# Reworked reciprocal square root helper: GpSimd power seed, one Newton step, and a new constant tile in the base pool

A Trainium2 kernel in Tile, reviewed for correctness before it was run.

## The reference

~~~python
import math
import jax, jax.numpy as jnp
from jax import lax
import numpy as np
D_MODEL = 1024
BATCH = 1
SEQ = 256
DEPTH = 2
N_MIXERS = 2
N_GLA_LAYERS = (DEPTH + 1) // 2
N_SB_LAYERS = DEPTH // 2
D_FF = 2816
EPS = 1e-6
GLA_HEADS = 4
GLA_DK = D_MODEL // 2
GLA_DV = D_MODEL
GLA_HK = GLA_DK // GLA_HEADS
GLA_HV = GLA_DV // GLA_HEADS
GLA_GATE_RANK = 16
GLA_GATE_TAU = 16.0
GLA_CHUNK = 64
GLA_IN_COLS = GLA_DK + GLA_DK + GLA_DV + GLA_DV + GLA_GATE_RANK
SB_HEADS = 16
SB_HD = D_MODEL // SB_HEADS
SB_QBLOCK = 128
SB_IN_COLS = 3 * D_MODEL
def rmsnorm(x, g):
    xf = x.astype(jnp.float32)
    y = xf * lax.rsqrt(jnp.mean(xf * xf, axis=-1, keepdims=True) + EPS)
    return (y * g.astype(jnp.float32)).astype(x.dtype)
def swiglu(h, w_gate, w_up, w_down):
    return (jax.nn.silu(h @ w_gate) * (h @ w_up)) @ w_down
def gla_mixer(h, w_in, w_gk2, b_gk, o_norm, w_out):
    B, S, _ = h.shape
    nc = S // GLA_CHUNK
    proj = h @ w_in
    q, k, v, g, gk_lr = jnp.split(
        proj, [GLA_DK, 2 * GLA_DK, 2 * GLA_DK + GLA_DV, 2 * GLA_DK + 2 * GLA_DV], axis=-1)
    log_a = jax.nn.log_sigmoid((gk_lr @ w_gk2 + b_gk).astype(jnp.float32)) / GLA_GATE_TAU
    def to_chunks(t, d):
        return t.astype(jnp.float32).reshape(B, nc, GLA_CHUNK, GLA_HEADS, d).transpose(1, 0, 3, 2, 4)
    qc = to_chunks(q, GLA_HK) * (GLA_HK ** -0.5)
    kc = to_chunks(k, GLA_HK)
    vc = to_chunks(v, GLA_HV)
    bc = jnp.cumsum(to_chunks(log_a, GLA_HK), axis=3)
    causal = jnp.tril(jnp.ones((GLA_CHUNK, GLA_CHUNK), dtype=bool))
    def step(state, inp):
        q_t, k_t, v_t, b_t = inp
        o_inter = jnp.einsum('bhtk,bhkv->bhtv', q_t * jnp.exp(b_t), state)
        diff = b_t[:, :, :, None, :] - b_t[:, :, None, :, :]
        decay = jnp.exp(jnp.where(causal[:, :, None], diff, -jnp.inf))
        scores = jnp.einsum('bhtk,bhtsk,bhsk->bhts', q_t, decay, k_t)
        o_intra = jnp.einsum('bhts,bhsv->bhtv', scores, v_t)
        b_last = b_t[:, :, -1, :]
        k_dec = k_t * jnp.exp(b_last[:, :, None, :] - b_t)
        state = jnp.exp(b_last)[..., None] * state + jnp.einsum('bhsk,bhsv->bhkv', k_dec, v_t)
        return state, o_inter + o_intra
    state0 = jnp.zeros((B, GLA_HEADS, GLA_HK, GLA_HV), jnp.float32)
    _, o = lax.scan(step, state0, (qc, kc, vc, bc))
    o = o.transpose(1, 0, 3, 2, 4).reshape(B, S, GLA_HEADS, GLA_HV)
    o = rmsnorm(o, o_norm).reshape(B, S, GLA_DV)
    o = o.astype(h.dtype) * jax.nn.silu(g)
    return o @ w_out
def sb_mixer(h, w_in, w_out):
    B, S, _ = h.shape
    nb = S // SB_QBLOCK
    q, k, v = jnp.split(h @ w_in, 3, axis=-1)
    def heads(t):
        return t.reshape(B, S, SB_HEADS, SB_HD).transpose(0, 2, 1, 3)
    q, k, v = heads(q), heads(k), heads(v)
    q_blocks = q.reshape(B, SB_HEADS, nb, SB_QBLOCK, SB_HD).transpose(2, 0, 1, 3, 4)
    s_pos = jnp.arange(S)
    scale = 1.0 / math.sqrt(SB_HD)
    def block(args):
        idx, q_blk = args
        z = jnp.einsum('bhtd,bhsd->bhts', q_blk, k).astype(jnp.float32) * scale
        t_pos = idx * SB_QBLOCK + jnp.arange(SB_QBLOCK)
        mask = s_pos[None, :] < t_pos[:, None]
        sp = jnp.where(mask, jax.nn.softplus(z), 0.0)
        rem = lax.cumsum(sp, axis=3, reverse=True) - sp
        weights = jnp.where(mask, jnp.exp(jax.nn.log_sigmoid(z) - rem), 0.0)
        return jnp.einsum('bhts,bhsd->bhtd', weights.astype(v.dtype), v)
    o = lax.map(block, (jnp.arange(nb), q_blocks))
    o = o.transpose(1, 0, 3, 2, 4).reshape(B, S, D_MODEL)
    return o @ w_out
def first_inputs(seed: int = 0) -> dict:
    key = jax.random.key(seed)
    ks = jax.random.split(key, 24)
    f32 = jnp.float32
    def nrm(k, shape, fan_in, gain=1.0):
        return jax.random.normal(k, shape, f32) * (gain * fan_in ** -0.5)
    def gain(k, shape):
        return 1.0 + 0.02 * jax.random.normal(k, shape, f32)
    return {
        "x": jax.random.normal(ks[0], (BATCH, SEQ, D_MODEL), f32),
        "ffn1_norm": gain(ks[1], (DEPTH, D_MODEL)),
        "ffn1_w_gate": nrm(ks[2], (DEPTH, D_MODEL, D_FF), D_MODEL),
        "ffn1_w_up": nrm(ks[3], (DEPTH, D_MODEL, D_FF), D_MODEL),
        "ffn1_w_down": nrm(ks[4], (DEPTH, D_FF, D_MODEL), D_FF),
        "mix_norm": gain(ks[5], (DEPTH, D_MODEL)),
        "ffn2_norm": gain(ks[6], (DEPTH, D_MODEL)),
        "ffn2_w_gate": nrm(ks[7], (DEPTH, D_MODEL, D_FF), D_MODEL),
        "ffn2_w_up": nrm(ks[8], (DEPTH, D_MODEL, D_FF), D_MODEL),
        "ffn2_w_down": nrm(ks[9], (DEPTH, D_FF, D_MODEL), D_FF),
        "gla_w_in": nrm(ks[10], (N_GLA_LAYERS, D_MODEL, GLA_IN_COLS), D_MODEL),
        "gla_w_gk2": nrm(ks[11], (N_GLA_LAYERS, GLA_GATE_RANK, GLA_DK), GLA_GATE_RANK),
        "gla_b_gk": 0.1 * jax.random.normal(ks[12], (N_GLA_LAYERS, GLA_DK), f32),
        "gla_o_norm": gain(ks[13], (N_GLA_LAYERS, GLA_HV)),
        "gla_w_out": nrm(ks[14], (N_GLA_LAYERS, GLA_DV, D_MODEL), GLA_DV),
        "sb_w_in": nrm(ks[15], (N_SB_LAYERS, D_MODEL, SB_IN_COLS), D_MODEL),
        "sb_w_out": nrm(ks[16], (N_SB_LAYERS, D_MODEL, D_MODEL), D_MODEL),
        "final_norm": gain(ks[17], (D_MODEL,)),
    }
def first_block(x, ffn1_norm, ffn1_w_gate, ffn1_w_up, ffn1_w_down, mix_norm,
              ffn2_norm, ffn2_w_gate, ffn2_w_up, ffn2_w_down,
              gla_w_in, gla_w_gk2, gla_b_gk, gla_o_norm, gla_w_out,
              sb_w_in, sb_w_out, final_norm):
    for i in range(DEPTH):
        x = x + 0.5 * swiglu(rmsnorm(x, ffn1_norm[i]), ffn1_w_gate[i], ffn1_w_up[i], ffn1_w_down[i])
        h = rmsnorm(x, mix_norm[i])
        j = i // N_MIXERS
        if i % N_MIXERS == 0:
            y = gla_mixer(h, gla_w_in[j], gla_w_gk2[j], gla_b_gk[j], gla_o_norm[j], gla_w_out[j])
        else:
            y = sb_mixer(h, sb_w_in[j], sb_w_out[j])
        x = x + y.astype(x.dtype)
        x = x + 0.5 * swiglu(rmsnorm(x, ffn2_norm[i]), ffn2_w_gate[i], ffn2_w_up[i], ffn2_w_down[i])
    return rmsnorm(x, final_norm)
DEPTH_2 = 1
D_MIX = D_MODEL
D_CONV = D_MIX // 2
D_ATTN = D_MIX - D_CONV
CONV_WIDTH = 3
CONV_GROUPS = 8
HEAD_DIM = 64
V_DIM = 2 * HEAD_DIM
N_HEADS = D_ATTN // V_DIM
Q_WIDTH = N_HEADS * 2 * HEAD_DIM
D_IN = 3 * D_CONV + 2 * Q_WIDTH + N_HEADS * V_DIM
Q_BLOCK = 128
N_EXPERT_GROUPS = 4
EXPERTS_PER_GROUP = 8
TOP_K = 2
D_EXPERT = D_MODEL // 2
def rms_norm(x, g):
    xf = x.astype(jnp.float32)
    y = xf * lax.rsqrt(jnp.mean(xf * xf, axis=-1, keepdims=True) + EPS)
    return (y * g.astype(jnp.float32)).astype(x.dtype)
def lambda_init(layer_idx):
    return 0.8 - 0.6 * math.exp(-0.3 * layer_idx)
def causal_depthwise_conv(u, w):
    K = w.shape[0]
    S = u.shape[1]
    up = jnp.pad(u, ((0, 0), (K - 1, 0), (0, 0)))
    y = up[:, 0:S, :] * w[0]
    for k in range(1, K):
        y = y + up[:, k:k + S, :] * w[k]
    return y
def short_conv_group(xc, b_gate, c_gate, conv_w, conv_out_g):
    y = b_gate * causal_depthwise_conv(c_gate * xc, conv_w)
    Bsz, S, _ = y.shape
    yg = y.reshape(Bsz, S, CONV_GROUPS, D_CONV // CONV_GROUPS)
    yg = rms_norm(yg, jnp.ones((D_CONV // CONV_GROUPS,), y.dtype))
    return yg.reshape(Bsz, S, D_CONV) * conv_out_g.astype(y.dtype)
def diff_attention_group(q, k, v, q_norm_g, k_norm_g, lq1, lk1, lq2, lk2, subln_g, lam_init):
    Bsz, S, _ = q.shape
    q = rms_norm(q.reshape(Bsz, S, N_HEADS, 2, HEAD_DIM), q_norm_g) * (HEAD_DIM ** -0.5)
    k = rms_norm(k.reshape(Bsz, S, N_HEADS, 2, HEAD_DIM), k_norm_g)
    v = v.reshape(Bsz, S, N_HEADS, V_DIM)
    qT = q.transpose(0, 2, 3, 1, 4)
    kT = k.transpose(0, 2, 3, 1, 4)
    vT = v.transpose(0, 2, 1, 3)
    lam = (jnp.exp(jnp.sum(lq1.astype(jnp.float32) * lk1.astype(jnp.float32)))
           - jnp.exp(jnp.sum(lq2.astype(jnp.float32) * lk2.astype(jnp.float32)))
           + lam_init)
    key_pos = jnp.arange(S)
    n_blocks = S // Q_BLOCK
    def one_block(i):
        start = i * Q_BLOCK
        qb = lax.dynamic_slice_in_dim(qT, start, Q_BLOCK, axis=3)
        s = jnp.einsum('bhcqd,bhckd->bhcqk', qb, kT).astype(jnp.float32)
        q_pos = start + jnp.arange(Q_BLOCK)
        mask = key_pos[None, :] <= q_pos[:, None]
        s = jnp.where(mask, s, -jnp.inf)
        p = jax.nn.softmax(s, axis=-1)
        a = (p[:, :, 0] - lam * p[:, :, 1]).astype(vT.dtype)
        return jnp.einsum('bhqk,bhkv->bqhv', a, vT)
    out = lax.map(one_block, jnp.arange(n_blocks))
    out = out.transpose(1, 0, 2, 3, 4).reshape(Bsz, S, N_HEADS, V_DIM)
    out = rms_norm(out, subln_g) * (1.0 - lam_init)
    return out.reshape(Bsz, S, D_ATTN)
def hierarchical_moe(h, w_router_group, w_router_expert, w_gate, w_up, w_down):
    T = h.shape[0]
    G, E = N_EXPERT_GROUPS, EXPERTS_PER_GROUP
    p_group = jax.nn.softmax(jnp.einsum('td,dg->tg', h, w_router_group).astype(jnp.float32), axis=-1)
    g_idx = jnp.argmax(p_group, axis=-1)
    g_gate = jnp.max(p_group, axis=-1)
    logits_e = jnp.einsum('td,de->te', h, w_router_expert).astype(jnp.float32).reshape(T, G, E)
    logits_sel = jnp.take_along_axis(logits_e, g_idx[:, None, None], axis=1)[:, 0]
    top_vals, top_idx = lax.top_k(logits_sel, TOP_K)
    top_w = jax.nn.softmax(top_vals, axis=-1)
    exp_w = jnp.sum(jax.nn.one_hot(top_idx, E, dtype=jnp.float32) * top_w[..., None], axis=1)
    comb = (jax.nn.one_hot(g_idx, G, dtype=jnp.float32)[:, :, None]
            * exp_w[:, None, :] * g_gate[:, None, None]).astype(h.dtype)
    y = jnp.zeros_like(h)
    for g in range(G):
        hg = jnp.einsum('td,edf->tef', h, w_gate[g])
        hu = jnp.einsum('td,edf->tef', h, w_up[g])
        act = jax.nn.silu(hg) * hu * comb[:, g, :, None]
        y = y + jnp.einsum('tef,efd->td', act, w_down[g])
    return y
def second_inputs(seed: int = 0) -> dict:
    key = jax.random.key(seed)
    ks = jax.random.split(key, 20)
    f32 = jnp.float32
    G, E, F = N_EXPERT_GROUPS, EXPERTS_PER_GROUP, D_EXPERT
    def nrm(k, shape, scale):
        return jax.random.normal(k, shape, f32) * scale
    return {
        "x": nrm(ks[0], (BATCH, SEQ, D_MODEL), 1.0),
        "attn_norm_g": 1.0 + nrm(ks[1], (DEPTH_2, D_MODEL), 0.02),
        "w_in": nrm(ks[2], (DEPTH_2, D_MODEL, D_IN), D_MODEL ** -0.5),
        "conv_w": nrm(ks[3], (DEPTH_2, CONV_WIDTH, D_CONV), CONV_WIDTH ** -0.5),
        "conv_out_g": 1.0 + nrm(ks[4], (DEPTH_2, D_CONV), 0.02),
        "q_norm_g": 1.0 + nrm(ks[5], (DEPTH_2, HEAD_DIM), 0.02),
        "k_norm_g": 1.0 + nrm(ks[6], (DEPTH_2, HEAD_DIM), 0.02),
        "lambda_q1": nrm(ks[7], (DEPTH_2, HEAD_DIM), 0.1),
        "lambda_k1": nrm(ks[8], (DEPTH_2, HEAD_DIM), 0.1),
        "lambda_q2": nrm(ks[9], (DEPTH_2, HEAD_DIM), 0.1),
        "lambda_k2": nrm(ks[10], (DEPTH_2, HEAD_DIM), 0.1),
        "attn_subln_g": 1.0 + nrm(ks[11], (DEPTH_2, V_DIM), 0.02),
        "w_out": nrm(ks[12], (DEPTH_2, D_MIX, D_MODEL), D_MIX ** -0.5),
        "ffn_norm_g": 1.0 + nrm(ks[13], (DEPTH_2, D_MODEL), 0.02),
        "w_router_group": nrm(ks[14], (DEPTH_2, D_MODEL, G), D_MODEL ** -0.5),
        "w_router_expert": nrm(ks[15], (DEPTH_2, D_MODEL, G * E), D_MODEL ** -0.5),
        "w_exp_gate": nrm(ks[16], (DEPTH_2, G, E, D_MODEL, F), D_MODEL ** -0.5),
        "w_exp_up": nrm(ks[17], (DEPTH_2, G, E, D_MODEL, F), D_MODEL ** -0.5),
        "w_exp_down": nrm(ks[18], (DEPTH_2, G, E, F, D_MODEL), F ** -0.5),
    }
def second_block(x, attn_norm_g, w_in, conv_w, conv_out_g, q_norm_g, k_norm_g,
              lambda_q1, lambda_k1, lambda_q2, lambda_k2, attn_subln_g, w_out,
              ffn_norm_g, w_router_group, w_router_expert, w_exp_gate, w_exp_up, w_exp_down):
    Bsz, S, D = x.shape
    split_points = [D_CONV, 2 * D_CONV, 3 * D_CONV,
                    3 * D_CONV + Q_WIDTH, 3 * D_CONV + 2 * Q_WIDTH]
    h = x
    for l in range(DEPTH_2):
        lam_init = lambda_init(l)
        hn = rms_norm(h, attn_norm_g[l])
        proj = jnp.einsum('bsd,de->bse', hn, w_in[l])
        xc, b_gate, c_gate, q, k, v = jnp.split(proj, split_points, axis=-1)
        y_conv = short_conv_group(xc, b_gate, c_gate, conv_w[l], conv_out_g[l])
        y_attn = diff_attention_group(q, k, v, q_norm_g[l], k_norm_g[l],
                                      lambda_q1[l], lambda_k1[l], lambda_q2[l], lambda_k2[l],
                                      attn_subln_g[l], lam_init)
        mix = jnp.concatenate([y_conv, y_attn], axis=-1)
        h = h + jnp.einsum('bse,ed->bsd', mix, w_out[l])
        hn2 = rms_norm(h, ffn_norm_g[l]).reshape(Bsz * S, D)
        y_ffn = hierarchical_moe(hn2, w_router_group[l], w_router_expert[l],
                                 w_exp_gate[l], w_exp_up[l], w_exp_down[l])
        h = h + y_ffn.reshape(Bsz, S, D)
    return h
def setup_inputs(seed=0):
    out = dict(first_inputs(seed))
    for name, value in second_inputs(seed + 1).items():
        if name != "x":
            out[name + "_2"] = value
    return out
def reference(
    x, ffn1_norm, ffn1_w_gate, ffn1_w_up, ffn1_w_down, mix_norm, ffn2_norm, ffn2_w_gate,
    ffn2_w_up, ffn2_w_down, gla_w_in, gla_w_gk2, gla_b_gk, gla_o_norm, gla_w_out, sb_w_in,
    sb_w_out, final_norm, attn_norm_g_2, w_in_2, conv_w_2, conv_out_g_2, q_norm_g_2, k_norm_g_2,
    lambda_q1_2, lambda_k1_2, lambda_q2_2, lambda_k2_2, attn_subln_g_2, w_out_2, ffn_norm_g_2,
    w_router_group_2, w_router_expert_2, w_exp_gate_2, w_exp_up_2, w_exp_down_2,
):
    x = first_block(
        x, ffn1_norm, ffn1_w_gate, ffn1_w_up, ffn1_w_down, mix_norm, ffn2_norm, ffn2_w_gate,
        ffn2_w_up, ffn2_w_down, gla_w_in, gla_w_gk2, gla_b_gk, gla_o_norm, gla_w_out, sb_w_in,
        sb_w_out, final_norm,
    )
    return second_block(
        x, attn_norm_g_2, w_in_2, conv_w_2, conv_out_g_2, q_norm_g_2, k_norm_g_2, lambda_q1_2,
        lambda_k1_2, lambda_q2_2, lambda_k2_2, attn_subln_g_2, w_out_2, ffn_norm_g_2,
        w_router_group_2, w_router_expert_2, w_exp_gate_2, w_exp_up_2, w_exp_down_2,
    )
_drawn_inputs = setup_inputs
def setup_inputs(seed=0):
    import zlib
    import numpy as np
    out = dict(_drawn_inputs(seed))
    spreads = {}
    factors = {'conv_out_g_2': 12.511,
     'q_norm_g_2': 4.094,
     'k_norm_g_2': 4.936,
     'lambda_k2_2': 3.907,
     'attn_subln_g_2': 13.408,
     'lambda_q1_2': 2.948,
     'ffn_norm_g_2': 5.352}
    for name, (base, spread) in spreads.items():
        noise = np.random.default_rng([zlib.crc32(name.encode()), seed]).standard_normal(out[name].shape)
        drawn = base * np.exp(spread * noise) if base else spread * noise
        out[name] = __import__('jax').numpy.asarray(drawn.astype(out[name].dtype))
    for name, factor in factors.items():
        out[name] = (out[name] * factor).astype(out[name].dtype)
    return out
~~~

## The kernel before

This version passed the check below.

Parts that the change does not touch are left out, as marked.

~~~python
import math
from contextlib import ExitStack
import numpy as np
import concourse.bass as bass
import concourse.tile as tile
from concourse import mybir
F32 = mybir.dt.float32
F32R = mybir.dt.float32r
BF16 = mybir.dt.bfloat16
I32 = mybir.dt.int32
U8 = mybir.dt.uint8
AF = mybir.ActivationFunctionType
OP = mybir.AluOpType
AX = mybir.AxisListType
P = 128
T = 256
D = 1024
ND = D // P
DFF = 2816
NF = DFF // P
EPS = 1e-6
TW = 2048
NE = 32
GAP = 104
SCRATCH = 2048
EXTRA = 2
SL = 32
CAP = 32
LAM_INIT = 0.8 - 0.6 * math.exp(-0.3 * 0)
def weight_plan():
    plan = []
    def ffn(which, l):
        for j in range(NF // 2 + 1):
            if j < NF // 2:
                plan.append(("gu", which, l, 2 * j))
                plan.append(("gu", which, l, 2 * j + 1))
            if j > 0:
                plan.append(("dn", which, l, j - 1))
    def cols(name, l, lo, hi):
        for c in range(lo, hi, 256):
            plan.append(("col", name, l, c))
    ffn("ffn1", 0)
    cols("gla_w_in", 0, 0, 3072)
    cols("gla_w_out", 0, 0, 1024)
    ffn("ffn2", 0)
    ffn("ffn1", 1)
    for g in range(4):
        for s in range(3):
            cols("sb_w_in", 0, s * 1024 + g * 256, s * 1024 + g * 256 + 256)
    cols("sb_w_out", 0, 0, 1024)
    ffn("ffn2", 1)
    for s in (3, 4):
        cols("w_in_2", 0, s * 512, s * 512 + 512)
    for g in range(2):
        for s in (0, 2, 1):
            cols("w_in_2", 0, s * 512 + g * 256, s * 512 + g * 256 + 256)
    cols("w_in_2", 0, 2560, 3072)
    cols("w_out_2", 0, 0, 1024)
    for e in range(NE):
        for j in range(4):
            plan.append(("gx", "w_exp", e, j))
        for j in range(2):
            plan.append(("dx", "w_exp", e, j))
    return plan
def pack_weights(inp, plan):
    out = np.empty((len(plan), P, TW), np.float32)
    for n, (kind, name, l, j) in enumerate(plan):
        if kind == "gu":
            o = out[n].reshape(P, ND, 2, P)
            for s, part in enumerate(("_w_gate", "_w_up")):
                w = inp[name + part][l][:, j * P:(j + 1) * P]
                o[:, :, s, :] = w.reshape(ND, P, P).transpose(1, 0, 2)
        elif kind == "dn":
            w = inp[name + "_w_down"][l][j * 256:(j + 1) * 256]
            out[n].reshape(P, 2, D)[:] = w.reshape(2, P, D).transpose(1, 0, 2)
        elif kind == "col":
            w = inp[name][l][:, j:j + 256]
            out[n].reshape(P, ND, 256)[:] = w.reshape(ND, P, 256).transpose(1, 0, 2)
        elif kind == "gx":
            o = out[n].reshape(P, 2, 2, 512)
            for s, part in enumerate(("_gate_2", "_up_2")):
                w = inp[name + part][0][l // 8, l % 8][j * 256:(j + 1) * 256]
                o[:, :, s, :] = w.reshape(2, P, 512).transpose(1, 0, 2)
        else:
# ... lines 85 to 89 left out
SMALL = [("ffn1_norm", 16), ("mix_norm", 16), ("ffn2_norm", 16), ("final_norm", 8), ("attn_norm_g_2", 8),
# ... lines 91 to 118 left out
CONST = [("ident", P), ("ntri", P), ("before", P), ("negs", P), ("negc", P), ("half", 2),
# ... lines 120 to 155 left out
class Feed:
    RING = 4
# ... lines 158 to 163 left out
    def part(self, name, dtype):
        if name in self.first:
            return self.first.pop(name)
        return self.pool.tile([P, TW], dtype, name=name, tag=name, bufs=self.RING)
    def add(self, tiles):
        self.free += tiles
        self.load()
# ... lines 171 to 179 left out
    def load_pieces(self, between):
# ... lines 181 to 183 left out
        for i, load in enumerate(between):
            if load is not None:
                load()
            self.nc.sync.dma_start(out=r[:, i * w:(i + 1) * w], in_=src[:, i * w:(i + 1) * w])
        self.raw[self.nl] = r
        self.nl += 1
    def split_pieces(self, n):
        i = self.ns
        r = self.raw.pop(i)
        hi, lo = self.other.pop(i) if i in self.other else (self.part("whi", F32R), self.part("wlo", F32R))
        self.cut[i] = (hi, lo)
        self.ns += 1
        w = TW // n
        for j in range(n):
            o = slice(j * w, (j + 1) * w)
            self.nc.scalar.activation(hi[:, o], r[:, o], AF.Copy)
            if n == 1:
                yield
            self.nc.vector.tensor_sub(lo[:, o], r[:, o], hi[:, o].bitcast(F32))
            if j == n - 1 and i >= self.M - self.RING:
                self.free.append(self.part("raw", F32))
            yield
    def split_to(self, n):
        while self.ns < min(n, self.M):
            self.load()
            for _ in self.split_pieces(1):
                pass
        self.load()
    def halves(self):
        self.load()
        parts = self.split_pieces(1)
        next(parts)
        yield
        next(parts)
        self.load()
        yield
    def take(self, key):
        assert self.plan[self.at] == key, (self.plan[self.at], key)
        i = self.at
        self.at += 1
        if i >= self.M:
            return self.raw.pop(i)
        self.split_to(i + 1)
        return self.cut.pop(i)
    def done(self):
        self.add([self.part("whi", F32), self.part("wlo", F32)])
    def ahead(self, n=None):
        self.split_to(self.at + (self.RING - 1 if n is None else n))
def body(ctx, tc, xin, small, cst, masks, groups, wts, out):
    nc = tc.nc
    PS = bass.MemoryType.PSUM
    plan = weight_plan()
    soff, swid = small_offsets()
    coff, cwid = const_offsets()
    base = ctx.enter_context(tc.tile_pool(name="base", bufs=1))
    psum = ctx.enter_context(tc.tile_pool(name="psum", bufs=4, space=PS))
    ctx.enter_context(tc.manual_schedule())
    mm = nc.tensor.matmul
    xT = base.tile([P, ND, T], F32, name="xT")
    sm = base.tile([P, swid], F32, name="sm")
    ct = base.tile([P, cwid], F32, name="ct")
    parts = {n: base.tile([P, TW], d, name=n, tag=n, bufs=Feed.RING) for n, d in (("raw", F32), ("whi", F32R),
                                                                                   ("wlo", F32R))}
    g0 = base.tile([P, ND], F32, name="g0")
    ones = base.tile([P, 2], F32, name="ones")
    rt = base.tile([P, 2], F32, name="rt")
    for n in ("nv2", "ny2", "nt2"):
        base.tile([P, 2], F32, name=n, tag=n, bufs=2)
    base.tile([P, GAP], F32, name="gap")
    hhi = base.tile([P, ND, T], F32R, name="hhi")
    hlo = base.tile([P, ND, T], F32R, name="hlo")
    ssq = base.tile([P, 2, 512], F32, name="ssq")
    rb = base.tile([P, T], F32, name="rb")
    feed = Feed(nc, base, wts, plan)
    feed.first = parts
    nc.scalar.dma_start(out=g0, in_=small[:, 0:ND])
    feed.load_pieces([lambda j=j: nc.sync.dma_start(out=xT[:, 2 * j:2 * j + 2, :], in_=xin[:, 2 * j:2 * j + 2, :])
                      for j in range(4)])
    feed.load_pieces([None] * 4)
    feed.load()
    nc.sync.dma_start(out=ct, in_=cst)
    nc.sync.dma_start(out=sm, in_=small)
    def S(name, a=0, b=None):
        o, w = soff[name]
        return sm[:, o + a:o + (w if b is None else b)]
    def C(name, a=0, b=None):
        o, w = coff[name]
        return ct[:, o + a:o + (w if b is None else b)]
    nc.gpsimd.memset(ones, 1.0)
    one = ones[:, 0:1]
    ident = C("ident")
    def bank(name):
        return psum.tile([P, 512], F32, name=name, tag="ps", bufs=4)
    half2 = {}
    def banks(name):
        return half2["pool"].tile([P, 2, 512], F32, name=name, tag="two", bufs=2)
    def turn_over(n):
        nc.gpsimd.memset(rb, 0.0)
        b = bank("zero")
        for _ in range(n):
            mm(b[:, :T], lhsT=rb[:, :P], rhs=rb, start=True, stop=True)
    def four(pool, name):
        return [pool.tile([P, 512], F32, name=f"{name}{k}") for k in range(4)]
    in_place = [None]
    def tables(name):
        if in_place[0] != name:
            nc.scalar.preload_act_table_set(name)
        in_place[0] = name
    EXPLN, SILU = "natural_log_exp_and_others", "silu_and_others"
    def rsqrt_steps(pool, src, n, scale, name, dst=None):
        v = src
        if scale is not None:
            v = pool.tile([P, n], F32, name=name + "v", tag=f"nv{n}", bufs=2)
            nc.vector.tensor_scalar(v, src, scale, EPS, op0=OP.mult, op1=OP.add)
            yield
        y = pool.tile([P, n], F32, name=name + "y", tag=f"ny{n}", bufs=2)
        t = pool.tile([P, n], F32, name=name + "t", tag=f"nt{n}", bufs=2)
        nc.vector.tensor_scalar(t.bitcast(I32), v.bitcast(I32), 1, None, op0=OP.arith_shift_right)
        yield
        nc.vector.tensor_scalar(y.bitcast(I32), t.bitcast(I32), -1.0, float(0x5F3759DF), op0=OP.mult, op1=OP.add)
        yield
        for k in range(3):
            nc.vector.scalar_tensor_tensor(t, y, -0.5, y, op0=OP.mult, op1=OP.mult)
            yield
            nc.vector.tensor_mul(t, t, v)
            yield
            o = y if dst is None or k < 2 else dst
            nc.vector.scalar_tensor_tensor(o, t, 1.5, y, op0=OP.add, op1=OP.mult)
            if k < 2:
                yield
        return o
    def rsqrt(pool, src, n, scale, name, dst=None):
        steps = rsqrt_steps(pool, src, n, scale, name, dst)
        while True:
            try:
                next(steps)
            except StopIteration as end:
                return end.value
    def cut_pair(j, g):
        for c in (2 * j, 2 * j + 1):
            nc.scalar.activation(hhi[:, c, :], xT[:, c, :], AF.Copy, scale=g[:, c:c + 1])
            nc.vector.scalar_tensor_tensor(hlo[:, c, :], xT[:, c, :], g[:, c:c + 1], hhi[:, c, :].bitcast(F32),
                                           op0=OP.mult, op1=OP.subtract)
    def squares(j, other=None):
        other = ssq[:, 1, :] if other is None else other
        src = xT[:, 2 * j:2 * j + 2, :].rearrange("p c t -> p (c t)")
        if j == 0:
            nc.scalar.activation(ssq[:, 0, :], src, AF.Square)
        else:
            nc.scalar.activation(other, src, AF.Square)
            (nc.gpsimd if j < 3 else nc.vector).tensor_add(ssq[:, 0, :], ssq[:, 0, :], other)
        if j == 3:
            fold(ssq[:, 0, :])
    def fold(s):
        nc.vector.tensor_add(s[:, :T], s[:, :T], s[:, T:])
    held = {}
    def stats_sums(ms=None):
        if ms is None:
            ms = bank("ms")
        held["ms"] = ms
        for tb in range(2):
            mm(ms[:, tb:tb + 1], lhsT=ssq[:, 0, tb * P:tb * P + P], rhs=one, start=True, stop=True)
        rsqrt(base, ms[:, 0:2], 2, 1.0 / D, "rs", rt)
    def spread(dst, col):
        for tb in range(2):
            mm(dst[:, tb * P:(tb + 1) * P], lhsT=col(tb).to_broadcast([P, P]), rhs=ident, start=True, stop=True)
    def stats_spread():
        b = held["ms"][:, T:]
        spread(b, lambda tb: rt[:, tb:tb + 1])
        nc.vector.tensor_copy(rb, b)
    def finish(j, acc, g):
        x2 = xT[:, 2 * j:2 * j + 2, :].rearrange("p c t -> p (c t)")
        nc.vector.tensor_add(x2, x2, acc)
        if callable(g):
            g(j)
        else:
            cut_pair(j, g)
            squares(j)
    def mm3(o, whi, wlo, xhi, xlo, start, stop):
        mm(o, lhsT=whi, rhs=xhi, start=start, stop=False, skip_group_check=True)
        mm(o, lhsT=whi, rhs=xlo, start=False, stop=False, skip_group_check=True)
        mm(o, lhsT=wlo, rhs=xhi, start=False, stop=stop, skip_group_check=True)
    def order(first):
        if not first:
            return [(s, c, c == 0) for s in range(2) for c in range(ND)]
        return [(s, c, s == 0 and c == 0) for j in range(4) for s in range(2) for c in (2 * j, 2 * j + 1)]
    def ffn(which, l, gnext, at=0, again=None):
        with tc.tile_pool(name="ffn", bufs=2) as pool, tc.tile_pool(name="ffna", bufs=1, space=PS) as pacc:
            acc = four(pacc, "acc")
            act = {}
# ... lines 374 to 396 left out
            def evac(f, b):
                gp = pool.tile([P, T], F32, name="gp")
                sg = pool.tile([P, T], F32, name="sg")
                up = pool.tile([P, T], F32, name="up")
                hi = pool.tile([P, T], F32R, name="ahi", bufs=7)
                lo = pool.tile([P, T], F32R, name="alo", bufs=7)
# ... lines 403 to 438 left out
    def out_proj(name, rows, gnext, early=None, mid=None, last=False):
        mid = iter(mid or ())
        def cut(q):
            if last:
                feed.done()
        def part(q, hi, lo, acc, cs, first, last):
            for c in cs:
                for s in range(2):
                    o = c * 256 + s * P
                    mm3(acc[:, s * T:(s + 1) * T], hi[:, o:o + P], lo[:, o:o + P], *rows(c),
                        first and c == cs[0] and s == 0, last and c == cs[-1] and s == 1)
        late = [c for c in range(ND) if c not in (early or ())]
        held = []
        for q in range(4):
# ... lines 453 to 486 left out
            else:
                part(q, *t, acc, (early or []) + late, True, True)
                if q < 3:
                    feed.ahead()
# ... lines 491 to 497 left out
    def proj_t(key, post=None, mid=None, first=False, ahead=None):
        hi, lo = feed.take(key)
        b = bank("pj")
        for s, c, opens in order(first):
            o = c * 256 + s * P
            mm3(b[:, s * T:(s + 1) * T], hi[:, o:o + P], lo[:, o:o + P], hhi[:, c, :], hlo[:, c, :], opens, c == ND - 1)
            if mid is not None and s == 0 and c == ND - 1:
                mid()
        if post is not None:
            post(b)
        feed.ahead(ahead)
        return b
    def proj_v(key, evac, mid=None, post=None):
        hi, lo = feed.take(key)
        b = bank("pv")
        for tb in range(2):
            ts = slice(tb * P, tb * P + P)
            o = b[:, tb * T:(tb + 1) * T]
            for c in range(ND):
# ... lines 517 to 519 left out
                mm(o, lhsT=hlo[:, c, ts], rhs=hi[:, w], start=False, stop=(c == ND - 1))
            if mid is not None and tb == 0:
                mid()
        for tb in range(2):
            evac(tb, b[:, tb * T:(tb + 1) * T])
        if post is not None:
            post()
        feed.ahead()
    def gla(gnext):
        with tc.tile_pool(name="gla", bufs=1) as pool, tc.tile_pool(name="glaa", bufs=1, space=PS) as pacc:
            half2["pool"] = pacc
            H, K, G4 = 4, 64, (P, 4, T)
            qT = pool.tile(G4, F32, name="qT")
            kT = pool.tile(G4, F32, name="kT")
            bT = pool.tile(G4, F32, name="bT")
            w0 = pool.tile(G4, F32, name="w0")
            w1 = pool.tile(G4, F32, name="w1")
            qk0 = pool.tile(G4, F32, name="qk0")
            qk1 = pool.tile(G4, F32, name="qk1")
            vt = pool.tile([P, 2, D], F32, name="vt")
            gT = pool.tile([P, ND, T], F32, name="gT")
            kk = gT[:, 4:6, :].rearrange("p c t -> p (c t)").rearrange("p (h t) -> p h t", h=4)
            qq = gT[:, 6:8, :].rearrange("p c t -> p (c t)").rearrange("p (h t) -> p h t", h=4)
            eb = pool.tile([P, 16], F32, name="eb")
            st = pool.tile([P, 4, 3, P], F32, name="st")
            rs = gT[:, 0:4, :].rearrange("p c t -> p (c t)")
            lr = pool.tile([33, T], F32, name="lr")
            lrw = pool.tile([P, 2, ND * 16], F32R, name="lrw")
            mk = pool.tile([P, 7 * 64], U8, name="mk")
            def flat(t):
                return t.rearrange("p h t -> p (h t)")
            nc.gpsimd.memset(rs, 1.0)
            nc.gpsimd.memset(rs.rearrange("p (n k) -> p n k", k=K)[:, :, 0:1], 0.0)
            nc.gpsimd.memset(lr, 0.0)
            nc.gpsimd.memset(lr[32:33, :], 1.0)
            dg = pool.tile([P, P], F32, name="dg")
            nc.sync.dma_start(out=dg, in_=masks[:, :P])
            nc.sync.dma_start(out=flat(w1)[:, :7 * 64], in_=masks[:, P:])
            nc.gpsimd.tensor_copy(mk, flat(w1)[:, :7 * 64])
            nc.scalar.activation(lrw[:, 0, :], S("lr"), AF.Copy)
            nc.vector.tensor_sub(lrw[:, 1, :], S("lr"), lrw[:, 0, :].bitcast(F32))
# ... lines 561 to 565 left out
            GK = 1.0 / math.sqrt(P)
# ... lines 567 to 587 left out
            nc.vector.scalar_tensor_tensor(flat(w0), zf, 0.0, flat(w0), op0=OP.min, op1=OP.subtract)
            nc.vector.tensor_tensor_scan(flat(bT), rs, flat(w0), 0.0, OP.mult, OP.add)
            nc.vector.tensor_mul(kT[:, 0:2, :], pair(b), rb2)
            b64 = flat(bT).rearrange("p (n k) -> p n k", k=K)
            last = b64[:, :, K - 1:K]
            nc.gpsimd.tensor_sub(flat(w0).rearrange("p (n k) -> p n k", k=K), last.to_broadcast([P, 16, K]), b64)
            nc.scalar.activation(flat(w1), flat(bT), AF.Exp, scale=1.0 / 16)
            nc.scalar.activation(eb, last.rearrange("p n k -> p (n k)"), AF.Exp, scale=1.0 / 16)
# ... lines 596 to 599 left out
            def products(n):
                m, w, qk = levels[n], ws[n % 2], qks[(n + 1) % 2]
                wb = blocks(w, m)
                if n > 1:
                    bb = blocks(bT, m)
                    ref = bb[:, :, 0, m - 1:m].to_broadcast([P, 512 // m, m])
                    nc.gpsimd.tensor_sub(wb[:, :, 1, :], bb[:, :, 1, :], ref)
                    nc.gpsimd.tensor_sub(wb[:, :, 0, :], ref, bb[:, :, 0, :])
                    nc.scalar.activation(flat(w), flat(w), AF.Exp, scale=1.0 / 16)
                wl, wr = (w0, w1) if n == 1 else (w, w)
# ... lines 610 to 678 left out
            for h in range(H):
# ... lines 680 to 686 left out
                nc.scalar.activation(s, b, AF.Square)
                nc.gpsimd.tensor_add(s[:, :T], s[:, :T], s[:, T:])
                nc.vector.tensor_copy(flat(t1[h // 2])[:, (h % 2) * 512:(h % 2 + 1) * 512], b)
            oss = bank("oss")
# ... lines 691 to 714 left out
            pool.tile([P, 80], F32, name="gap")
            ohi = pool.tile([P, ND, T], F32R, name="ohi")
            olo = pool.tile([P, ND, T], F32R, name="olo")
# ... lines 718 to 729 left out
    def sb(gnext):
        with tc.tile_pool(name="sb", bufs=2) as pool, tc.tile_pool(name="sba", bufs=1, space=PS) as pacc:
            half2["pool"] = pacc
            ohi = pool.tile([P, ND, T], F32R, name="ohi", bufs=1)
            olo = pool.tile([P, ND, T], F32R, name="olo", bufs=1)
            cb = pool.tile([P, 2, P], BF16, name="cb", bufs=1)
            nones = pool.tile([P, P], F32R, name="nones", bufs=1)
            ntri = pool.tile([P, P], F32R, name="ntri", bufs=1)
            nc.gpsimd.tensor_copy(cb[:, 0, :], ident)
            nc.gpsimd.tensor_copy(cb[:, 1, :], C("negs"))
            nc.scalar.activation(ntri, C("ntri"), AF.Copy)
            nc.scalar.activation(nones, ident, AF.Copy, scale=0.0, bias=-1.0)
            es = [[pool.tile([P, 2, 512], F32R, name=f"e{n}{i}", bufs=1) for n in ("hi", "lo")] for i in range(2)]
# ... lines 743 to 749 left out
            def scores(hc, qg, kg):
# ... lines 751 to 761 left out
                e = pool.tile([P, 2, W3], F32, name="e", tag="e", bufs=3)
# ... lines 763 to 765 left out
                nc.scalar.activation(e, e, AF.Ln, bias=1.0)
                nc.vector.scalar_tensor_tensor(e, z[:, :, :W3], 0.0, e, op0=OP.max, op1=OP.add)
                nc.vector.tensor_copy(hi, e)
                nc.vector.tensor_sub(lo, e, hi.bitcast(F32))
                return z, es[hc]
            def weights(z, e):
# ... lines 772 to 776 left out
                w = pool.tile([P, 2, W3], F32, name="w", tag="e", bufs=3)
# ... lines 778 to 788 left out
            def attention(g, ze, vg):
                ws = []
                for x in ze:
                    ws.append(weights(*x))
                    if g == 3 or x is ze[-1]:
                        yield
                for hc in range(2):
                    heads_out(2 * g + hc, hc, ws[hc], vg)
                yield
            pool.tile([P, 80], F32, name="gap", bufs=1)
            for i in range(EXTRA):
                feed.other[plan.index(("col", "sb_w_out", 0, i * 256))] = tuple(
                    pool.tile([P, TW], F32R, name=f"{n}{i}", bufs=1) for n in ("xhi", "xlo"))
            steps = iter(())
            tables(EXPLN)
            for g in range(4):
                qg = pool.tile([P, 2, T], F32, name="qg")
                kg = pool.tile([P, 2, T], F32, name="kg")
                vg = pool.tile([P, 2, T], F32, name="vg")
# ... lines 808 to 823 left out
    def final_pair(j):
# ... lines 825 to 831 left out
        if j:
            engine = nc.gpsimd if j < 3 else nc.vector
            engine.tensor_add(ssq[:, 0, :], ssq[:, 0, :], a)
            engine.tensor_add(ssq2, ssq2, b)
    def slab(pool, name, dtype=F32):
        return pool.tile([P, TW], dtype, name=name, tag=name, bufs=1)
    def mix2(pool, gnext):
# ... lines 839 to 844 left out
        sp = [slab(pool, "sF"), slab(pool, "sG")]
        feed.add([slab(pool, "sX")])
        cb = pool.tile([P, 2, P], BF16, name="cb2")
        rb1, rbb = ssq[:, 1, :T], ssq[:, 1, T:]
        sel = pool.tile([P, ND * P], F32, name="sel", tag="sel", bufs=1)[:2 * ND, :]
        nc.sync.dma_start(out=sel, in_=groups)
        rcT = pool.tile([P, T], F32, name="rcT", tag="yy", bufs=2)
        nlam = pool.tile([P, 4], F32, name="nlam")
        gq = pool.tile([P, 2], F32, name="gq")
        rt1 = pool.tile([P, 2], F32, name="rt1")
        nc.gpsimd.tensor_copy(cb[:, 0, :], ident)
        nc.gpsimd.tensor_copy(cb[:, 1, :], C("negc"))
        rb2 = rb[:, None, :].to_broadcast([P, 2, T])
        half = C("half")
# ... lines 859 to 861 left out
        def stats2():
# ... lines 863 to 868 left out
            v = pool.tile([P, 4], F32, name="v4")
            nc.vector.tensor_scalar(v[:, 0:2], ms[:, 0:2], 1.0 / D, EPS, op0=OP.mult, op1=OP.add)
            nc.vector.tensor_scalar(v[:, 2:4], v[:, 0:2], EPS, None, op0=OP.mult)
            nc.vector.scalar_tensor_tensor(v[:, 2:4], ms[:, 2:4], 1.0 / D, v[:, 2:4], op0=OP.mult, op1=OP.add)
            y = rsqrt(pool, v, 4, None, "rs4")
            nc.vector.tensor_copy(rt1, y[:, 0:2])
# ... lines 875 to 885 left out
        def rows64(r, n, name):
# ... lines 887 to 891 left out
            return rT
        def spread64(dst, rT, n, i):
            mm(dst, lhsT=sel[:2 * n, i * P:(i + 1) * P], rhs=rT, start=True, stop=True)
        def lam():
            for k in range(2):
# ... lines 897 to 900 left out
            nc.vector.tensor_sub(nlam[:, 2:3], nlam[:, 1:2], nlam[:, 0:1])
            nc.vector.tensor_scalar(nlam[:, 2:3], nlam[:, 2:3], -LAM_INIT, None, op0=OP.add)
            nc.vector.tensor_scalar(gq[:, 0:1], S("q_norm_g_2"), 0.125, None, op0=OP.mult)
            nc.vector.tensor_scalar(gq[:, 1:2], S("attn_subln_g_2"), 1.0 - LAM_INIT, None, op0=OP.mult)
# ... lines 905 to 907 left out
        def head_scores(h0):
            parts = (slice(0, P), slice(P, 3 * P))
            out = []
            for h in (h0, h0 + 1):
# ... lines 912 to 924 left out
                mx = pool.tile([P, 16], F32, name="mx", bufs=2)
# ... lines 926 to 939 left out
        def differences(ps):
            parts = (slice(0, P), slice(P, 3 * P))
            for p, mx in ps:
# ... lines 943 to 945 left out
                for tb, ts in enumerate(parts):
                    i = 12 + 2 * tb
                    nc.scalar.activation(p[:, 1, ts], p[:, 1, ts], AF.Copy, scale=mx[:, i + 1:i + 2])
                    nc.vector.scalar_tensor_tensor(p[:, 0, ts], p[:, 0, ts], mx[:, i:i + 1], p[:, 1, ts], op0=OP.mult,
                                                   op1=OP.add)
            return [p for p, _ in ps]
        def turned(h, p):
# ... lines 953 to 970 left out
        lam()
        def scaled(dst):
            return lambda b: nc.vector.tensor_mul(dst, pair(b), rb2)
        def both(b):
            scaled(q[:, 0:2, :])(b0)
# ... lines 976 to 995 left out
        def conv_c(g, u, first, last=None):
            def convolve(b):
                first()
                nc.vector.tensor_mul(u, pair(b), u)
                for c in range(2):
# ... lines 1001 to 1003 left out
                    nc.vector.scalar_tensor_tensor(y[:, 1:], u[:, c, :T - 1], S("conv_w_2", 4 + n, 5 + n), y[:, 1:],
                                                   op0=OP.mult, op1=OP.add)
                    nc.vector.scalar_tensor_tensor(y[:, 2:], u[:, c, :T - 2], S("conv_w_2", n, n + 1), y[:, 2:],
                                                   op0=OP.mult, op1=OP.add)
                if last is not None:
                    last()
            proj_t(("col", "w_in_2", 0, c_w + g * 256), convolve, ahead=2 if g else None)
        def conv_b(g, last=None):
            bs = h32[:, 6:8, :]
            y = yT[:, 2 * g:2 * g + 2, :]
            def gated(b):
                scaled(bs)(b)
                nc.vector.tensor_mul(y, y, bs)
                nc.scalar.activation(bs, y, AF.Square)
                if last is not None:
                    last()
            proj_t(("col", "w_in_2", 0, 512 + g * 256), gated)
# ... lines 1021 to 1080 left out
        conv_c(1, u, next_heads, lambda: held.update(p=differences(held["p"])))
        feed.add([slab(pool, "sA"), slab(pool, "sF")])
        aT = held["aT"]
        p = held["p"]
        ysq = conv_b(1, lambda: conv_norm(0, conv_spread(held["rc"])))
        aT += [turned(2 + h, x) for h, x in enumerate(p)]
        feed.add([slab(pool, "sG")])
        value(0, lambda: held.update(rc=conv_sums(1, ysq)))
        head_out(0, aT[0])
# ... lines 1090 to 1100 left out
        value(1, sums, last_heads)
        feed.add([slab(pool, "sC")])
        r23 = out_sums(2)
        def tail():
            out_norm(0, held["r01"])
            yield
            out_norm(2, r23)
            feed.add([slab(pool, "sB")])
            yield
            residual(3)
        out_proj("w_out_2", lambda c: (mhi[:, c, :], mlo[:, c, :]), gnext, early=[0, 1, 2, 3], mid=tail(), last=True)
    def router_pair(j, s=None):
        if j == 2:
            logits(0)
        for c in (2 * j, 2 * j + 1) if s is None else (2 * j + s,):
            nc.scalar.activation(h32[:, c, :], xT[:, c, :], AF.Copy, scale=S("ffn_norm_g_2", c, c + 1))
        if s is not None:
            nc.scalar.activation(ssq[:, 1, s * T:(s + 1) * T], xT[:, 2 * j + s, :], AF.Square)
            return
# ... lines 1120 to 1123 left out
        else:
            nc.scalar.activation(ssq[:, 1, :], src, AF.Square)
            nc.gpsimd.tensor_add(ssq[:, 0, :], ssq[:, 0, :], ssq[:, 1, :])
    def logits(j, s=None):
        lb = held["lb"]
        for c in (2 * j, 2 * j + 1) if s is None else (2 * j + s,):
            for tb in range(2):
                mm(lb[:, 0, tb * 36:tb * 36 + 36], lhsT=h32[:, c, tb * P:(tb + 1) * P], rhs=S("wr", c * 36, c * 36 + 36),
# ... lines 1132 to 1141 left out
    def route():
        V = nc.vector
# ... lines 1144 to 1158 left out
        tr = turned_tokens()
        norm = rsqrt_steps(base, ms, 2, 1.0 / D, "rs", rt)
        def carry(j):
            mm(acc[j], lhsT=ident, rhs=xT[:, 2 * j:2 * j + 2, :].rearrange("p c t -> p (c t)"), start=True, stop=False,
# ... lines 1163 to 1176 left out
        dn = C("down32")
        def first(dst, src, top, tmp, w):
            for tb in range(2):
                V.scalar_tensor_tensor(tmp[:, tb], src[:, tb], top[:, tb], dn[:, :w], op0=OP.is_equal, op1=OP.mult)
            do(V.reduce_max, m3[:, :, 0], tmp, axis=AX.X)
            do(V.tensor_tensor, dst, tmp, m3[:, :, 0:1].to_broadcast([P, 2, w]), op=OP.is_equal)
        ready = False
        do(V.reduce_max, m1[:, :, 0], gl, axis=AX.X)
        first(gh, gl, m1[:, :, 0:1], gx, 4)
        do(V.tensor_scalar, gx, gh, 2e30, -1e30, op0=OP.mult, op1=OP.add)
        ready = True
        for tb in range(2):
# ... lines 1189 to 1191 left out
        first(h1, ex, m2[:, :, 0:1], tmp, NE)
        do(V.scalar_tensor_tensor, ex, h1, -3e30, ex, op0=OP.mult, op1=OP.add)
        do(V.reduce_max, m2[:, :, 1], ex, axis=AX.X)
        first(h2, ex, m2[:, :, 1:2], tmp, NE)
# ... lines 1196 to 1212 left out
        def weigh():
            V.tensor_scalar(m2[:, :, 3:4], m2[:, :, 2:3], 1.0, None, op0=OP.add)
            V.tensor_mul(m2[:, :, 3:4], m2[:, :, 3:4], m1[:, :, 2:3])
            V.reciprocal(m3[:, :, 1:2], m2[:, :, 3:4])
# ... lines 1217 to 1220 left out
        def places():
# ... lines 1222 to 1226 left out
            V.tensor_copy(svT, wg[:NE, P:3 * P])
            V.tensor_scalar(h1, sv, float(CAP + 1), None, op0=OP.is_ge)
            V.tensor_mul(rest, h1, comb)
            V.reduce_max(m3[:, 0, 3:4], wg[:, 0:NE], axis=AX.X)
            V.tensor_copy(most, m3[0:1, 0, 3:4])
        V.scalar_tensor_tensor(sv, rk.rearrange("p (t e) -> p t e", t=2), 1.0, sel, op0=OP.add, op1=OP.mult)
        V.tensor_copy(gs, gl)
        V.tensor_mul(m1[:, :, 1], m1[:, :, 0], rt)
# ... lines 1235 to 1243 left out
    def one_hot(q, pool):
        pq = pool.tile([P, 2, 8, SL], F32R, name="pq", tag="pq", bufs=1)
# ... lines 1246 to 1249 left out
    def moe(pool, spare, acc, pq0, weigh, places, carry):
        nhi = hhi.rearrange("p c t -> p (c t)").rearrange("p (b d) -> p b d", b=2)
        nlo = hlo.rearrange("p c t -> p (c t)").rearrange("p (b d) -> p b d", b=2)
        V = nc.vector
        X, CS = {}, {}
        gp = pool.tile([P, ND * P], F32, name="gp", tag="sel", bufs=1).rearrange("p (k t) -> p k t", k=4)
        W = 256
        rows = [slice(q * SL, (q + 1) * SL) for q in range(4)]
        held_y = []
        def gather_steps(q):
            pq = one_hot(q, pool if q % 2 else late) if q else pq0
            yield
            X[q] = slab(pool, "sE" if q % 2 else "sD").rearrange("p (c e s) -> p c e s", c=ND, e=8)
            for j in range(ND // 2):
# ... lines 1264 to 1273 left out
                else:
                    nc.scalar.activation(x2, b, AF.Copy)
                yield
            b = bank("cb")
            for e in range(8):
# ... lines 1279 to 1282 left out
            CS[q] = pool.tile([P, 8], F32, name="csl", bufs=2)
            V.tensor_copy(CS[q], b[:, :8])
            yield
        def gate_up(e):
            x = X[e // 8]
            b = bank("gx")
            for j in range(4):
                w = feed.take(("gx", "w_exp", e, j))
                for c in (2 * j, 2 * j + 1):
                    for q in range(4):
                        o = (c % 2) * D + q * W
                        mm(b[rows[q], :W], lhsT=x[:, c, e % 8, :], rhs=w[:, o:o + W], start=(c == 0), stop=(c == ND - 1),
                           skip_group_check=True)
                if w is not spare:
                    feed.add([w])
                if j == 2 and held_y:
                    scatter(e - 1, *held_y.pop())
# ... lines 1300 to 1302 left out
        def act(s):
# ... lines 1304 to 1307 left out
            sg = pool.tile([P, 2, 2, SL], F32, name="sg2", bufs=2)
# ... lines 1309 to 1311 left out
        def down(e, a):
            b = bank("y")
            for j in range(2):
                w = feed.take(("dx", "w_exp", e, j))
                for i in range(2):
                    for q in range(4):
                        o = i * D + q * W
                        mm(b[rows[q], :W], lhsT=a[:, i, j, :], rhs=w[:, o:o + W], start=(j == 0 and i == 0),
                           stop=(j == 1 and i == 1), skip_group_check=True)
                feed.add([w])
            y = pool.tile([P, W], F32, name="yy", tag="yy", bufs=2)
            V.tensor_scalar(y, b[:, :W], CS[e // 8][:, e % 8:e % 8 + 1], None, op0=OP.mult)
# ... lines 1324 to 1339 left out
        for e in range(NE):
# ... lines 1341 to 1345 left out
            if e == 0:
                for j in range(4):
                    carry(j)
                feed.add([xT.rearrange("p c t -> p (c t)")])
                places()
                next(steps)
# ... lines 1352 to 1364 left out
    def moe_rest(reg):
        V = nc.vector
        with tc.If(reg > CAP), tc.tile_pool(name="rest", bufs=1) as pool:
            nhi = hhi.rearrange("p c t -> p (c t)")
            nlo = hlo.rearrange("p c t -> p (c t)")
            tok = pool.tile([P, D], F32, name="tok")
# ... lines 1371 to 1382 left out
            rT = pool.tile([NE, T], F32, name="rT")
# ... lines 1384 to 1388 left out
            with tc.For_i(0, NE, 1) as e:
                w = pool.tile([P, 6, TW], F32, name="wr")
                wt = pool.tile([P, T], F32, name="wt")
                a = pool.tile([P, 4, T], F32, name="ar")
                sg = pool.tile([P, T], F32, name="sr")
# ... lines 1394 to 1416 left out
    with tc.tile_pool(name="first", bufs=1) as pool:
        others = [None, ssq[:, 1, :]] + [pool.tile([P, 512], F32, name=f"sq{j}") for j in range(2)]
# ... lines 1419 to 1434 left out
    late = ctx.enter_context(tc.tile_pool(name="late", bufs=1))
    g12 = late.tile([P, ND], F32, name="g12")
    h32 = late.tile([P, ND, T], F32, name="h32")
    ssq2 = h32[:, 0:2, :].rearrange("p c t -> p (c t)")
    sv = late.tile([P, 2, NE], F32, name="sv")
    comb = late.tile([P, 2, NE], F32, name="comb")
    rest = late.tile([P, 2, NE], F32, name="rest")
    most = late.tile([1, 1], I32, name="most")
    svT = late.tile([NE, T], BF16, name="svT")
    idb = late.tile([NE, NE], BF16, name="idb")
    bcount = late.tile([P, 2, P], BF16, name="bcount")
    late.tile([P, 80], F32, name="gap0")
    late.tile([P, 2, 8, SL], F32R, name="pq", tag="pq", bufs=1)
    late.tile([P, 80], F32, name="gap1")
    nc.gpsimd.tensor_copy(idb, ident[:NE, :NE])
    nc.gpsimd.tensor_copy(bcount[:, 0, :], C("before"))
    nc.gpsimd.memset(bcount[:, 1, :], 1.0)
    nc.vector.tensor_mul(g12, S("final_norm"), S("attn_norm_g_2"))
    ffn("ffn2", 1, final_pair, at=1)
    plate = ctx.enter_context(tc.tile_pool(name="plate", bufs=1, space=PS))
    with tc.tile_pool(name="end", bufs=1) as pool:
        mix2(pool, router_pair)
        spare = slab(pool, "sE")
        feed.add([spare])
        routed = route()
        feed.add([h32.rearrange("p c t -> p (c t)")])
        used = moe(pool, spare, *routed)
    moe_rest(used)
_OUT = (P, ND, T)
def build(nc, arrays):
    aps = [nc.dram_tensor(n, a.shape, F32, kind="ExternalInput").ap() for n, a in arrays.items()]
    aps.append(nc.dram_tensor("out", _OUT, F32, kind="ExternalOutput").ap())
# ... lines 1467 to 1488 left out
~~~

## The change

The helper `rsqrt_steps` serves every RMS normalisation and used an integer bit trick followed by three Newton steps, all on the Vector engine. The new version takes the seed from a GpSimd elementwise power with exponent -0.5 and refines it with a single Newton step on Vector. A constant tile `mhalf` supplies the exponent. `GAP` shrinks by the same size, so everything after it in the base pool keeps its address.

~~~diff
--- before.py
+++ after.py
@@ -20,9 +20,9 @@
 NF = DFF // P
 EPS = 1e-6
 TW = 2048
 NE = 32
-GAP = 104
+GAP = 72
 SCRATCH = 2048
 EXTRA = 2
 SL = 32
 CAP = 32
@@ -246,8 +246,9 @@
                                                                                    ("wlo", F32R))}
     g0 = base.tile([P, ND], F32, name="g0")
     ones = base.tile([P, 2], F32, name="ones")
     rt = base.tile([P, 2], F32, name="rt")
+    mhalf = base.tile([P, 32], F32, name="mhalf")
     for n in ("nv2", "ny2", "nt2"):
         base.tile([P, 2], F32, name=n, tag=n, bufs=2)
     base.tile([P, GAP], F32, name="gap")
     hhi = base.tile([P, ND, T], F32R, name="hhi")
@@ -269,8 +270,9 @@
     def C(name, a=0, b=None):
         o, w = coff[name]
         return ct[:, o + a:o + (w if b is None else b)]
     nc.gpsimd.memset(ones, 1.0)
+    nc.gpsimd.memset(mhalf, -0.5)
     one = ones[:, 0:1]
     ident = C("ident")
     def bank(name):
         return psum.tile([P, 512], F32, name=name, tag="ps", bufs=4)
@@ -297,21 +299,16 @@
             nc.vector.tensor_scalar(v, src, scale, EPS, op0=OP.mult, op1=OP.add)
             yield
         y = pool.tile([P, n], F32, name=name + "y", tag=f"ny{n}", bufs=2)
         t = pool.tile([P, n], F32, name=name + "t", tag=f"nt{n}", bufs=2)
-        nc.vector.tensor_scalar(t.bitcast(I32), v.bitcast(I32), 1, None, op0=OP.arith_shift_right)
+        nc.gpsimd.tensor_tensor(y, v, mhalf[:, :n], op=OP.pow)
         yield
-        nc.vector.tensor_scalar(y.bitcast(I32), t.bitcast(I32), -1.0, float(0x5F3759DF), op0=OP.mult, op1=OP.add)
+        nc.vector.scalar_tensor_tensor(t, y, -0.5, y, op0=OP.mult, op1=OP.mult)
         yield
-        for k in range(3):
-            nc.vector.scalar_tensor_tensor(t, y, -0.5, y, op0=OP.mult, op1=OP.mult)
-            yield
-            nc.vector.tensor_mul(t, t, v)
-            yield
-            o = y if dst is None or k < 2 else dst
-            nc.vector.scalar_tensor_tensor(o, t, 1.5, y, op0=OP.add, op1=OP.mult)
-            if k < 2:
-                yield
+        nc.vector.tensor_mul(t, t, v)
+        yield
+        o = y if dst is None else dst
+        nc.vector.scalar_tensor_tensor(o, t, 1.5, y, op0=OP.add, op1=OP.mult)
         return o
     def rsqrt(pool, src, n, scale, name, dst=None):
         steps = rsqrt_steps(pool, src, n, scale, name, dst)
         while True:
~~~

## The check

The check is the build for the chip, then a run in the instruction-level simulator with its race detector on. The run must end, and the outputs must be finite and agree with the reference within bounds. The ways it can end:

A. it passes
B. a data race: two accesses to the same memory (SBUF, PSUM or DRAM) that nothing orders, a PSUM bank conflict among them
C. a semaphore race: a wait that different increments can meet, or an increment or clear that is not ordered with a wait and can change what the wait sees
D. deadlock or hang: instructions wait on each other for ever, whether the build finds the cycle, the simulator stops, or the run times out
E. NaN or inf turns up in an output or on the way
F. wrong values: finite, but they differ from the reference by more than the check allows
G. a read of memory that was never written or still holds another tile's data, or an access out of bounds
H. the build refuses the kernel: no space, an operand or instruction that the hardware rules do not allow, or a check of the builder such as low-precision accumulation
I. the chip stops the program with an error

## The review, before the run

**Operand legality of the new instruction.** `nc.gpsimd.tensor_tensor(y, v, mhalf[:, :n], op=OP.pow)` is the only new kind of instruction, and it deserves the least trust. The Trainium skill's PSUM page says GpSimd can never touch PSUM, so each operand's memory matters.
- `y` and `mhalf` are SBUF tiles.
- When `scale` is given, `v` is a fresh SBUF tile and Vector does the PSUM read. This covers `rsqrt(base, ms[:, 0:2], 2, 1.0 / D, "rs", rt)` and the call in `route`.
- When `scale` is None, `v = src`. The one visible call is `rsqrt(pool, v, 4, None, "rs4")`, whose `v` is `pool.tile([P, 4], F32, name="v4")`, again SBUF.
- A hidden call with a PSUM source and no scale would be refused, but each normalisation needs EPS added, and the scaled path does that.

Whether the build accepts `pow` on this engine cannot be settled from the code shown. A tensor exponent on GpSimd, rather than a scalar immediate on Vector, looks like a form picked to fit the operator. All operands are fp32.

**Width of `mhalf`.** It has 32 columns. Visible `n` values are 2 and 4. The GLA output norm should need 4 heads × 2 token blocks = 8. `sel` has `2 * ND` = 16 rows and `spread64` uses `2 * n` of them. At most 8 chunks × 2 halves × 2 token blocks therefore gives 32 columns, which fits exactly.

**Initialisation and ordering.** `nc.gpsimd.memset(mhalf, -0.5)` fills the whole tile before any use and nothing writes it again.
- Vector writes `v`, GpSimd reads it and writes `y`, and Vector reads `y`. These are tracked tile accesses, so the framework places the semaphores, including the wait before GpSimd reuses a `ny{n}` slot.
- The two-buffer tags and their per-call allocation order are unchanged. `y` is now written before `t`, but they have separate tags.
- Under the manual schedule each engine follows program order and dependencies point backwards, so the extra engine hop closes no cycle.

**Memory layout.** `mhalf` takes 32 × 4 = 128 bytes per partition. `GAP` falls from 104 to 72 floats, which is 416 to 288 bytes and also 128. Both sizes are multiples of 32 bytes, so `hhi` and later tiles keep their offsets and the total does not grow. Of the tiles in use, only the small `nv2`, `ny2` and `nt2` tiles move.

**Generator protocol.** With a scale, the old helper yielded 1 + 2 + 3 + 3 + 2 = 11 times; the new one yields 4 times. `rsqrt` drains until `StopIteration` and returns `end.value`, and `return o` is kept.
- `route` advances `norm` through `do`, whose body is hidden. If it calls `next` without a default, the shorter generator would raise at build time.
- If it uses a default and drains the remainder, finishing earlier is harmless. `rt` is consumed only later, in `V.tensor_mul(m1[:, :, 1], m1[:, :, 0], rt)`.

**Numerics.** The step forms t = -0.5·y², then t·v, then (t + 1.5)·y, which is y(1.5 - 0.5·v·y²), the right Newton step for v^-0.5. A seed with relative error e leaves about 1.5e², so a seed good to 1e-4 reaches about 1.5e-8, below fp32 rounding.
- `dst` is still honoured: `o = y if dst is None else dst`.
- `pow` of zero would give inf, then NaN. The scaled path adds EPS, and the `v4` columns add EPS or EPS times a positive value to sums of squares, so v > 0.
- Router choices change only if a near-tie is decided at last-bit level.

**PSUM.** No bank use changes. `ms` is read once into `v`, as before, and no matmul flag moves.

Chances: A 87, B 1, C 1, D 1, E 1, F 2, G 1, H 5, I 1.

Forecast: A.

## The result

The version passed the check. It also gave the right result on a Trainium2 chip.

## An earlier try

An earlier version of this change produced NaN or inf:

~~~text
NonfiniteError: rot_3219 has 29 nonfinite elements, 2.83203125%
~~~

From that version to this one:

~~~diff
--- before.py
+++ after.py
@@ -15,19 +15,19 @@
 P = 128
 T = 256
 D = 1024
 ND = D // P
 DFF = 2816
 NF = DFF // P
 EPS = 1e-6
 TW = 2048
 NE = 32
-GAP = 104
+GAP = 72
 SCRATCH = 2048
 EXTRA = 2
 SL = 32
 CAP = 32
 LAM_INIT = 0.8 - 0.6 * math.exp(-0.3 * 0)
 def weight_plan():
     plan = []
     def ffn(which, l):
         for j in range(NF // 2 + 1):
@@ -241,18 +241,19 @@
     mm = nc.tensor.matmul
     xT = base.tile([P, ND, T], F32, name="xT")
     sm = base.tile([P, swid], F32, name="sm")
     ct = base.tile([P, cwid], F32, name="ct")
     parts = {n: base.tile([P, TW], d, name=n, tag=n, bufs=Feed.RING) for n, d in (("raw", F32), ("whi", F32R),
                                                                                    ("wlo", F32R))}
     g0 = base.tile([P, ND], F32, name="g0")
     ones = base.tile([P, 2], F32, name="ones")
     rt = base.tile([P, 2], F32, name="rt")
+    mhalf = base.tile([P, 32], F32, name="mhalf")
     for n in ("nv2", "ny2", "nt2"):
         base.tile([P, 2], F32, name=n, tag=n, bufs=2)
     base.tile([P, GAP], F32, name="gap")
     hhi = base.tile([P, ND, T], F32R, name="hhi")
     hlo = base.tile([P, ND, T], F32R, name="hlo")
     ssq = base.tile([P, 2, 512], F32, name="ssq")
     rb = base.tile([P, T], F32, name="rb")
     feed = Feed(nc, base, wts, plan)
     feed.first = parts
@@ -264,18 +265,19 @@
     nc.sync.dma_start(out=ct, in_=cst)
     nc.sync.dma_start(out=sm, in_=small)
     def S(name, a=0, b=None):
         o, w = soff[name]
         return sm[:, o + a:o + (w if b is None else b)]
     def C(name, a=0, b=None):
         o, w = coff[name]
         return ct[:, o + a:o + (w if b is None else b)]
     nc.gpsimd.memset(ones, 1.0)
+    nc.gpsimd.memset(mhalf, -0.5)
     one = ones[:, 0:1]
     ident = C("ident")
     def bank(name):
         return psum.tile([P, 512], F32, name=name, tag="ps", bufs=4)
     half2 = {}
     def banks(name):
         return half2["pool"].tile([P, 2, 512], F32, name=name, tag="two", bufs=2)
     def turn_over(n):
         nc.gpsimd.memset(rb, 0.0)
@@ -292,19 +294,19 @@
     EXPLN, SILU = "natural_log_exp_and_others", "silu_and_others"
     def rsqrt_steps(pool, src, n, scale, name, dst=None):
         v = src
         if scale is not None:
             v = pool.tile([P, n], F32, name=name + "v", tag=f"nv{n}", bufs=2)
             nc.vector.tensor_scalar(v, src, scale, EPS, op0=OP.mult, op1=OP.add)
             yield
         y = pool.tile([P, n], F32, name=name + "y", tag=f"ny{n}", bufs=2)
         t = pool.tile([P, n], F32, name=name + "t", tag=f"nt{n}", bufs=2)
-        nc.gpsimd.tensor_tensor(y, v, ones.to_broadcast([P, n]) if n == 2 else v, op=OP.pow)
+        nc.gpsimd.tensor_tensor(y, v, mhalf[:, :n], op=OP.pow)
         yield
         nc.vector.scalar_tensor_tensor(t, y, -0.5, y, op0=OP.mult, op1=OP.mult)
         yield
         nc.vector.tensor_mul(t, t, v)
         yield
         o = y if dst is None else dst
         nc.vector.scalar_tensor_tensor(o, t, 1.5, y, op0=OP.add, op1=OP.mult)
         return o
     def rsqrt(pool, src, n, scale, name, dst=None):
~~~

## Which parts matter

Each of these was run through the same check:

- the change without its part at lines 24 to 24 (from `GAP = 104`) of the kernel before: passed the check
- the change without its part at lines 273 to 273 (from `one = ones[:, 0:1]`) of the kernel before: was refused by the build ("  line 1480, in kernel: build(nc, arrays) /   line 1463, in build: with tile.TileContext(nc) as tc, ExitStack() as ctx:")

## Why

**The seed.** `nc.gpsimd.tensor_tensor(y, v, mhalf[:, :n], op=OP.pow)` computes v^-0.5 because every column of `mhalf` holds -0.5. The following lines form t = -0.5·y², then t·v, then (t + 1.5)·y. This is one Newton step for v^-0.5, and it turns a relative seed error e into about 1.5e².

Going from three steps to one depends wholly on the quality of the seed. The old bit trick is off by a few per cent, so a single step from it would leave an error near 1e-3 (arithmetic, not run). The pass shows that the power seed plus one step stays within the bounds. It does not show how accurate the seed is, nor whether the step is needed at all.

**The exponent operand.** The earlier try decides this point. It ran the same Newton step with `ones.to_broadcast([P, n]) if n == 2 else v` as exponent.
- For n = 2 the seed was v itself. The step then gives v(1.5 - 0.5v³), which is correct only at v = 1.
- For other n the seed was v^v, which grows enormously once v is well above 1.

The tool reported `rot_3219 has 29 nonfinite elements, 2.83203125%`. 29 divided by that share is 1024 elements, the size of a [128, 8] tile. The helper names its scratch tile `name + "t"`, so `rot` fits the `t` tile of an eight-column call named "ro", in lines left out.

Overflow explains a failure in `t`. From v near 16, -0.5·y²·v passes the fp32 limit, while y = v^v stays finite up to almost 27. This link is an inference; the message names no instruction. The diff from that version to the passing one changes the exponent operand, adds the `mhalf` tile and memset that supply it, and shrinks `GAP`, which the check does not need, so the wrong exponent caused the failure.

**Initialisation.** `nc.gpsimd.memset(mhalf, -0.5)` is the only writer of `mhalf`, and it stands before every use. Without it the build refused the kernel. The printed part names only the call of `build` and the `TileContext` line and gives no reason. A tile that is read but never written fits.

**Ordering.** Vector writes `v`, GpSimd reads it and writes `y`, and Vector reads `y`. All are tracked tiles, so the framework places the waits. The visible operands are in SBUF: PSUM sums such as `ms[:, 0:2]` first pass through the Vector `tensor_scalar`, and the unscaled call takes the SBUF tile `v4`. An unscaled call with a PSUM source would put PSUM on GpSimd, which the Trainium skill's "PSUM — Partial Sum Buffer" page rules out (not run).

**Layout.** `mhalf` adds 32 × 4 = 128 bytes per partition, and `GAP` falling from 104 to 72 returns 128. With `GAP` left at 104 the check also passed, so the smaller gap is not needed for correctness or space. Whether keeping later offsets affects speed is not shown.

**Shorter generator.** A scaled call now yields 4 times instead of 11. The helper that advances `norm` in `route` is left out; the pass shows that it copes with the shorter sequence.

## On a chip

The simulator's arithmetic for GpSimd `pow` need not match the chip's rounding, and only one Newton step is left to absorb a difference. The run on a Trainium2 chip gave the right result, which closes that for the inputs it used. Nothing shown gives the accuracy of `pow` on the chip, or its behaviour for v far outside these ranges.

## The review in hindsight

The forecast was right. The deciding steps were the algebra, "t = -0.5·y², then t·v, then (t + 1.5)·y", checked against v^-0.5, together with tracing `mhalf` to a full-width memset before any use. The earlier try had the same Newton step and turned on the exponent operand; the other run turned on the memset that fills it.

The review named the `pow` instruction as the place of least trust and said openly that its acceptance by the build could not be read from the code. Its inference that a call with n = 8 exists agrees with the 1024-element tile in the earlier try's message.

One premise was supposed rather than shown: "a seed good to 1e-4". No printed line gives the accuracy of the seed, and the pass settles it only to within the check's bounds.

The layout paragraph computed the 128 bytes correctly. The run with the old `GAP` shows that this equality was not something the check depended on.

## What to carry to other kernels

When an iterative refinement is shortened because a better seed replaces a crude one, check the seed's operands first: the steps that remain cannot rescue a wrong exponent, and the earlier try ended in nonfinite values. Trace each new constant tile to a write that covers every column used, since removing the memset here stopped the build. When elementwise work moves to GpSimd, check that each operand is in SBUF, because the skill's PSUM page gives that engine no PSUM access.
